# A change to a kernel

A Trainium2 kernel in Tile for eight cores. Each change is traced through the code before it is run; then its result is given, and at the end why.

## The inputs

From the reference program:

~~~python
D_MODEL = 1024
BATCH = 1
SEQ = 256
DEPTH = 2
CHUNK = 64
SSM_WIDTH = D_MODEL // 2
SSM_GROUP = 16
SSM_GROUPS = SSM_WIDTH // SSM_GROUP
SSM_STATE = 64
DT_MIN = 1e-3
DT_MAX = 1e-1
ATT_WIDTH = D_MODEL // 2
ATT_HEAD_DIM = 64
ATT_HEADS = ATT_WIDTH // ATT_HEAD_DIM
LEFT_CHUNKS = 8
BAND = (LEFT_CHUNKS + 1) * CHUNK
MAX_REL = 128
N_REL = 2 * MAX_REL + 1
D_FF = ((8 * D_MODEL // 3 + 127) // 128) * 128
IN_WIDTH = SSM_WIDTH + 3 * ATT_WIDTH + 2 * D_MODEL
RMS_EPS = 1e-6
MASK_VALUE = -1e30
kernel_name = "hybrid_s5_chunkattn_macaron_sandwich"
_drawn_inputs = setup_float32
def setup_float32(seed: int = 0) -> dict:
    key = jax.random.key(0)
    ks = jax.random.split(key, 20)
    f32 = jnp.float32
    L, G, P, H = DEPTH, SSM_GROUPS, SSM_STATE, SSM_GROUP
    def nrm(k, shape, scale):
        return jax.random.normal(k, shape, f32) * scale
    x = jax.random.normal(ks[0], (BATCH, SEQ, D_MODEL), f32)
    norm_gains = 1.0 + nrm(ks[1], (L, 6, D_MODEL), 0.05)
    ffn_w_gate = nrm(ks[2], (L, 2, D_MODEL, D_FF), D_MODEL ** -0.5)
    ffn_w_up = nrm(ks[3], (L, 2, D_MODEL, D_FF), D_MODEL ** -0.5)
    ffn_w_down = nrm(ks[4], (L, 2, D_FF, D_MODEL), D_FF ** -0.5)
    w_in = nrm(ks[5], (L, D_MODEL, IN_WIDTH), D_MODEL ** -0.5)
    lam_re = -0.5 + nrm(ks[6], (L, G, P), 0.01)
    lam_im = jnp.pi * jnp.arange(P, dtype=f32) + nrm(ks[7], (L, G, P), 0.01)
    log_dt = math.log(DT_MIN) + jax.random.uniform(ks[8], (L, G), f32) * (math.log(DT_MAX) - math.log(DT_MIN))
    b_re = nrm(ks[9], (L, G, P, H), (2 * H) ** -0.5)
    b_im = nrm(ks[10], (L, G, P, H), (2 * H) ** -0.5)
    c_re = nrm(ks[11], (L, G, H, P), P ** -0.5)
    c_im = nrm(ks[12], (L, G, H, P), P ** -0.5)
    d_skip = nrm(ks[13], (L, G, H), 1.0)
    w_glu_val = nrm(ks[14], (L, SSM_WIDTH, SSM_WIDTH), SSM_WIDTH ** -0.5)
    w_glu_gate = nrm(ks[15], (L, SSM_WIDTH, SSM_WIDTH), SSM_WIDTH ** -0.5)
    w_out_ssm = nrm(ks[16], (L, SSM_WIDTH, D_MODEL), SSM_WIDTH ** -0.5)
    rel_bias = nrm(ks[17], (L, ATT_HEADS, N_REL), 0.1)
    w_out_att = nrm(ks[18], (L, ATT_WIDTH, D_MODEL), ATT_WIDTH ** -0.5)
    w_o = nrm(ks[19], (L, D_MODEL, D_MODEL), D_MODEL ** -0.5)
    return {"x": x, "norm_gains": norm_gains, "ffn_w_gate": ffn_w_gate,
            "ffn_w_up": ffn_w_up, "ffn_w_down": ffn_w_down, "w_in": w_in,
            "lam_re": lam_re, "lam_im": lam_im, "log_dt": log_dt,
            "b_re": b_re, "b_im": b_im, "c_re": c_re, "c_im": c_im,
            "d_skip": d_skip, "w_glu_val": w_glu_val, "w_glu_gate": w_glu_gate,
            "w_out_ssm": w_out_ssm, "rel_bias": rel_bias, "w_out_att": w_out_att,
            "w_o": w_o}
def setup_float32(seed=0):
    import zlib
    import numpy as np
    out = dict(_drawn_inputs(seed))
    spreads = {}
    factors = {}
    for name, (base, spread) in spreads.items():
        noise = np.random.default_rng([zlib.crc32(name.encode()), seed]).standard_normal(out[name].shape)
        drawn = base * np.exp(spread * noise) if base else spread * noise
        out[name] = __import__('jax').numpy.asarray(drawn.astype(out[name].dtype))
    for name, factor in factors.items():
        out[name] = (out[name] * factor).astype(out[name].dtype)
    return out
def setup_inputs():
    return {k: jnp.asarray(v).astype(jnp.bfloat16) for k, v in setup_float32(0).items()}
~~~

## The kernel

This version passes the check below. Lines that stand in the diff are not repeated here, as marked.

~~~python
import math
import numpy as np
import concourse.bass as bass
import concourse.tile as tile
from concourse import mybir
from concourse.masks import make_identity
ALL = ("core_a", "core_b", "hbm")
RG = [list(range(8))]
L = 2
NCH = 2
# ... lines 11 to 16 stand in the diff
I32 = mybir.dt.int32
A = mybir.AluOpType
F = mybir.ActivationFunctionType
X = mybir.AxisListType.X
EPS = 1e-6
MASK = -1e30
TWO_PI = 2.0 * math.pi
GELU_C = math.sqrt(2.0 / math.pi)
def input_shard_spec():
    return {
        "ffn_w_gate": (None, None, None, ALL),
        "ffn_w_up": (None, None, None, ALL),
        "ffn_w_down": (None, None, ALL, None),
        "lam_re": (None, ALL, None),
        "lam_im": (None, ALL, None),
        "log_dt": (None, ALL),
        "b_re": (None, ALL, None, None),
        "b_im": (None, ALL, None, None),
        "c_re": (None, ALL, None, None),
        "c_im": (None, ALL, None, None),
        "d_skip": (None, ALL, None),
        "w_glu_val": (None, None, ALL),
        "w_glu_gate": (None, None, ALL),
        "w_out_ssm": (None, None, ALL),
        "rel_bias": (None, ALL, None),
        "w_out_att": (None, None, ALL),
        "w_o": (None, ALL, None),
    }
def kernel(tc, ins, outs):
    nc = tc.nc
    out = outs[0]
    with (
        tc.sbuf_pool(name="const", bufs=1) as cp,
        tc.sbuf_pool(name="wts", bufs=1) as wp,
        tc.sbuf_pool(name="work", bufs=2) as sp,
        tc.sbuf_pool(name="xch", bufs=2) as xp,
        tc.psum_pool(name="psum", bufs=1) as pp,
    ):
        V, S, G, PE = nc.vector, nc.scalar, nc.gpsimd, nc.tensor
        def ps(tag, shape, dt, bufs):
            return pp.tile(shape, dt, name=tag, tag=tag, bufs=bufs)
        def ps_gu(shape, dt=F32):
            return ps("gu", shape, dt, 3)
        def ps_dn(shape, dt=F32):
# ... lines 61 to 80 stand in the diff
        V.tensor_copy(
            dt4[:].rearrange("a (g p) -> a g p", g=2), dtr[:].unsqueeze(2).to_broadcast([4, 2, 64])
        )
        WG, WU, WD = {}, {}, {}
        def load_ffn(l, f):
            g = wp.tile([128, KT, 352], BF, name=f"wg{l}{f}")
            u = wp.tile([128, KT, 352], BF, name=f"wu{l}{f}")
# ... lines 88 to 95 stand in the diff
            WG[l, f], WU[l, f], WD[l, f] = g, u, d
        WIN, WGLU, WSSM, WATT, WO = {}, {}, {}, {}, {}
        def load_mix(l):
            w = wp.tile([128, KT, 512], BF, name=f"win{l}")
            src = ins["w_in"][l].rearrange("(k p) n -> p k n", p=128)
            for dst, off, n in ((0, 0, 64), (64, 1536, 64), (128, 512, 64), (192, 1024, 64), (256, 2048, 128), (384, 3072, 128)):
                nc.sync.dma_start(out=w[:, :, dst : dst + n], in_=src[:, :, bass.ds(pid * n + off, n)])
            WIN[l] = w
# ... lines 104 to 151 stand in the diff
            yf = y0[:].bitcast(F32)
            a = sp.tile([128, n], F32, name="rs_a")
            V.scalar_tensor_tensor(a[:], yf, -0.703952253, yf, op0=A.mult, op1=A.mult)
            w = sp.tile([128, n], F32, name="rs_w")
            V.tensor_tensor(w[:], a[:], x_ps, op=A.mult)
            y = sp.tile([128, n], F32, name="rs_y")
            V.scalar_tensor_tensor(y[:], w[:], 0.703952253 * 2.38924456, yf, op0=A.add, op1=A.mult)
            return y
        def mean_sq(sq):
            ms = ps_sm([128, TO])
            for k in range(KT):
                PE.matmul(ms[:], onesd[:], sq[:, k * TO : (k + 1) * TO], start=(k == 0), stop=False)
            PE.matmul(ms[:], onesd[:], epst[:], start=False, stop=True)
            return ms
        def bc_feat(v):
# ... lines 167 to 177 stand in the diff
            S.activation(sq[:], xc.rearrange("p k i -> p (k i)"), F.Square)
            xg = sp.tile([128, KT, TO], F32, name="xg")
            G.tensor_tensor(xg[:], xc, bc_feat(gains[:, l, n, :]), op=A.mult)
            ms = mean_sq(sq)
# ... lines 182 to 261 stand in the diff
            S.activation(mag[:], lrdt[:], F.Exp)
            V.tensor_tensor(tn[:], li, dtv[:], op=A.mult)
            V.tensor_scalar(tn[:], tn[:], 1.0 / TWO_PI, None, op0=A.mult)
            MG = 12582912.0
            V.tensor_scalar(tr[:], tn[:], MG, MG, op0=A.add, op1=A.subtract)
            V.tensor_tensor(tn[:], tn[:], tr[:], op=A.subtract)
# ... lines 268 to 293 stand in the diff
            V.tensor_tensor(ni[:], mag[:], s1[:], op=A.mult)
            V.tensor_tensor(t1[:], lr, lr, op=A.mult)
            V.tensor_tensor(t2[:], li, li, op=A.mult)
            V.tensor_tensor(den[:], t1[:], t2[:], op=A.add)
            V.reciprocal(den[:], den[:])
            V.tensor_tensor(t1[:], nr[:], lr, op=A.mult)
            V.tensor_tensor(t2[:], ni[:], li, op=A.mult)
            V.tensor_tensor(t1[:], t1[:], t2[:], op=A.add)
            V.tensor_tensor(fre[:], t1[:], den[:], op=A.mult)
            V.tensor_tensor(t1[:], ni[:], lr, op=A.mult)
# ... lines 304 to 316 stand in the diff
            b16 = lambda v: v.unsqueeze(2).to_broadcast([128, 4, 16])
            V.tensor_tensor(u1[:], braw[:, :, 0, :], b16(fre[:]), op=A.mult)
            V.tensor_tensor(u2[:], braw[:, :, 1, :], b16(fim[:]), op=A.mult)
            V.tensor_tensor(bb[:, 0], u1[:], u2[:], op=A.subtract)
            V.tensor_tensor(u1[:], braw[:, :, 1, :], b16(fre[:]), op=A.mult)
            V.tensor_tensor(u2[:], braw[:, :, 0, :], b16(fim[:]), op=A.mult)
            V.tensor_tensor(bb[:, 1], u1[:], u2[:], op=A.add)
            bex = cp.tile([128, L, 2, 2, 128], BF, name="bex")
            G.memset(bex[:], 0.0)
            for j in range(2):
                for g in range(2):
                    o = j * 32 + g * 16
                    for l in range(L):
                        V.tensor_copy(
# ... lines 331 to 345 stand in the diff
                    PE.transpose(pb[:, q, :], bex[:, l, q // 2, q % 2, :], ident[:])
# ... lines 347 to 364 stand in the diff
            cs = slice(c * TC, (c + 1) * TC)
            def proj(dst, col):
                for k in range(KT):
                    PE.matmul(dst, w[:, k, col : col + 128], h[:, k], start=(k == 0), stop=(k == KT - 1))
            puv = ps_gu([128, TC])
            proj(puv[:], 0)
            uv = sp.tile([128, TC], BF, name="uv")
            S.copy(uv[:], puv[:])
            pqk = ps_gu([128, TC])
            proj(pqk[:], 128)
            S.mul(qT[l][0:64, cs], pqk[0:64, :], 0.125)
            V.tensor_copy(kT[l][0:64, cs], pqk[64:128, :])
# ... lines 377 to 391 stand in the diff
                init = 0.0 if c == 0 else zprev[l][:, ri, j, TC - 1 : TC]
                V.tensor_tensor_scan(
                    z[:, ri, j, :], mag[:, 2 * l + j : 2 * l + j + 1].to_broadcast([128, TC]), ww[:, ri, j, :],
                    init, op0=A.mult, op1=A.add,
                )
            zprev[l] = z
# ... lines 398 to 408 stand in the diff
            tg = sp.tile([128, 2, TC], BF, name="tg")
            S.activation(tg[:], pg[:], F.Tanh, scale=0.5)
            nk = (c + 1) * TC
            sc = ps_dn([128, T])
            PE.matmul(sc[:, 0:nk], qT[l][:, cs], kT[l][:, 0:nk], start=True, stop=False)
            for kb in range(c + 1):
                dt_ = DT0 if kb == c else DT1
                PE.matmul(sc[:, kb * TC : (kb + 1) * TC], dt_[:, l, :], flip[:], start=False, stop=(kb == c))
            nm = sp.tile([128, 1], F32, name="nm")
            V.tensor_reduce(nm[:], sc[:, 0:nk], axis=X, op=A.max, negate=True)
            pr = sp.tile([128, T], BF, name="pr")
            rsum = sp.tile([128, 1], F32, name="rsum")
            S.activation(pr[:, 0:nk], sc[:, 0:nk], F.Exp, bias=nm[:], accum_out=rsum[:])
            rin = sp.tile([128, 1], F32, name="rin")
            V.reciprocal(rin[:], rsum[:])
            V.tensor_scalar(pr[:, 0:nk], pr[:, 0:nk], rin[:], None, op0=A.mult)
            ppt = ps_sm([128, NCH, 128], BF)
            for kb in range(c + 1):
                PE.transpose(ppt[:, kb, :], pr[:, kb * 128 : (kb + 1) * 128], ident[:])
            pT = sp.tile([128, NCH, 128], BF, name="pT")
            V.tensor_copy(pT[:, 0 : c + 1, :], ppt[:, 0 : c + 1, :])
# ... lines 430 to 437 stand in the diff
            for j in range(2):
                seq += [(0, zc, 0, j), (1, zc, 1, j), (1, zs, 0, j), (2, zs, 1, j)]
            for i, (v_, zz, ri, j) in enumerate(seq):
                PE.matmul(py[:], CT[:, l, v_, j, :], zz[:, ri, j, :], start=False, stop=(i == 7))
            g1 = sp.tile([64, TC], F32, name="g1")
            S.activation(g1[:], py[0:64, :], F.Square)
# ... lines 444 to 469 stand in the diff
            V.tensor_tensor(mg[:], ma[:], mb[:], op=A.add)
            return rs_tokens([(WO[l][:, :], mg[:])], c, 0.125)
        load_mix(0)
        load_ffn(0, 1)
# ... lines 474 to 508 stand in the diff
~~~

## The check

Each version is built for the chip and then run in the instruction-level simulator with its race detector on. The run must end, and the outputs must be finite and agree with the reference within bounds. A version can fail by a data race, a semaphore race, a deadlock, NaN or inf, wrong values, a read of memory that it has not written, or a refusal by the build. The simulator fills memory that was never written with NaN and refuses most reads of bytes that still belong to an earlier tile. Tile gives a tile its slot at its first write; tiles of one tag take their slots in the order in which the code first writes them, while other ready work may be reordered; a deadlock over slots is found when the kernel is built. The race detector takes semaphore waits and drains, with what follows from them, as order. Queue order serves between TensorE's matmuls and transposes, except in the row-tile case below; on another engine it does not order a compute instruction's write after an earlier compute instruction's read, whatever the distance. It also counts as data races, when nothing orders them, two engines on one PSUM bank and 32-partition quadrant, reads included; two matmuls from different row tiles of one tiling mode into one bank and quadrant; and two Pool instructions in which different Q7 cores both read or both write the same 16 partitions, the cores being counted from each operand's start partition. A wait on an engine's compute instruction covers its earlier compute instructions. Most reads of SBUF or PSUM bytes last written under another tensor's name are refused, padding included.

## Change 1, to the kernel above

~~~diff
--- before.py
+++ after.py
@@ -11,6 +11,7 @@
 T = 256
 TC = T // NCH
 TO = TC // 8
+NEX = 48
 KT = 8
 BF = mybir.dt.bfloat16
 F32 = mybir.dt.float32
@@ -61,20 +62,15 @@
             return ps("dn", shape, dt, 2)
         def ps_sm(shape, dt=F32):
             return ps("sm", shape, dt, 3)
-        pid = nc.sync.partition_id()
-        xin = cp.tile([NCH * TO, 1024], BF, name="xin")
-        xr = ins["x"].rearrange("b (c r i) d -> b c r i d", c=NCH, r=8)
+        xall = cp.tile([128, NCH, 1024], BF, name="xall")
         for c in range(NCH):
-            nc.sync.dma_start(
-                out=xin[c * TO : (c + 1) * TO, :],
-                in_=xr[0, c, bass.ds(pid, 1), :, :].rearrange("r i d -> (r i) d"),
-            )
-        rows = cp.tile([128, 128], BF, name="rows")
+            nc.sync.dma_start(out=xall[:, c, :], in_=ins["x"][0, c * TC : (c + 1) * TC, :])
+        grow = cp.tile([96, 128], BF, name="grow")
+        S.dma_start(out=grow[:], in_=ins["norm_gains"].rearrange("l n (k p) -> (l n k) p", p=128))
+        rows = cp.tile([16, 128], BF, name="rows")
         V.memset(rows[:], 0.0)
-        S.dma_start(out=rows[0:96, :], in_=ins["norm_gains"].rearrange("l n (k p) -> (l n k) p", p=128))
-        S.dma_start(out=rows[96:100, :], in_=ins["lam_re"].rearrange("l (j g) p -> (l j) (g p)", g=2))
-        S.dma_start(out=rows[100:104, :], in_=ins["lam_im"].rearrange("l (j g) p -> (l j) (g p)", g=2))
-        S.dma_start(out=rows[104:106, 0:64], in_=ins["d_skip"].rearrange("l g h -> l (g h)"))
+        S.dma_start(out=rows[0:4, :], in_=ins["lam_re"].rearrange("l (j g) p -> (l j) (g p)", g=2))
+        S.dma_start(out=rows[4:8, :], in_=ins["lam_im"].rearrange("l (j g) p -> (l j) (g p)", g=2))
         dtr = cp.tile([4, 2], BF, name="dtr")
         S.dma_start(out=dtr[:], in_=ins["log_dt"].rearrange("l (j g) -> (l j) g", g=2))
         dt4 = cp.tile([4, 128], BF, name="dt4")
@@ -88,8 +84,9 @@
             d = wp.tile([128, 3, 1024], BF, name=f"wd{l}{f}")
             gs = ins["ffn_w_gate"][l, f].rearrange("(k p) n -> p k n", p=128)
             us = ins["ffn_w_up"][l, f].rearrange("(k p) n -> p k n", p=128)
-            nc.sync.dma_start(out=g[:], in_=gs)
-            nc.sync.dma_start(out=u[:], in_=us)
+            for t_, s_ in ((g, gs), (u, us)):
+                for k in (0, 4):
+                    nc.sync.dma_start(out=t_[:, k : k + 4, :], in_=s_[:, k : k + 4, :])
             ds_ = ins["ffn_w_down"][l, f]
             nc.sync.dma_start(out=d[:, 0:2, :], in_=ds_[0:256, :].rearrange("(k p) n -> p k n", p=128))
             nc.sync.dma_start(out=d[0:96, 2, :], in_=ds_[256:352, :])
@@ -104,48 +101,52 @@
             wg = wp.tile([128, 4, 128], BF, name=f"wglu{l}")
             ws = wp.tile([128, 4, 128], BF, name=f"wssm{l}")
             wa = wp.tile([128, 4, 128], BF, name=f"watt{l}")
-            for r in range(8):
-                sl = slice(r * 16, (r + 1) * 16)
-                rs = slice(r * 64, (r + 1) * 64)
-                for t_, col, nm, n in ((wg, 0, "w_glu_val", 64), (wg, 64, "w_glu_gate", 64), (ws, 0, "w_out_ssm", 128), (wa, 0, "w_out_att", 128)):
-                    nc.sync.dma_start(
-                        out=t_[sl, :, col : col + n],
-                        in_=ins[nm][l, rs, :].rearrange("(a p) n -> p a n", p=16),
-                    )
+            for t_, col, nm, n in ((wg, 0, "w_glu_val", 64), (wg, 64, "w_glu_gate", 64), (wa, 0, "w_out_att", 128), (ws, 0, "w_out_ssm", 128)):
+                nc.sync.dma_start(out=t_[:, :, col : col + n], in_=ins[nm][l].rearrange("(q a) n -> q a n", a=4))
             WGLU[l], WSSM[l], WATT[l] = wg, ws, wa
             wo = wp.tile([128, 1024], BF, name=f"wo{l}")
             nc.sync.dma_start(out=wo[:], in_=ins["w_o"][l])
             WO[l] = wo
         load_ffn(0, 0)
+        pid = nc.sync.partition_id()
+        xin = cp.tile([NCH * TO, 1024], BF, name="xin")
+        xr = ins["x"].rearrange("b (c r i) d -> b c r i d", c=NCH, r=8)
+        for c in range(NCH):
+            nc.sync.dma_start(
+                out=xin[c * TO : (c + 1) * TO, :],
+                in_=xr[0, c, bass.ds(pid, 1), :, :].rearrange("r i d -> (r i) d"),
+            )
+        rbs = cp.tile([L, 512], BF, name="rbs")
+        nc.sync.dma_start(out=rbs[:, 0:257], in_=ins["rel_bias"].rearrange("l o n -> (l o) n"))
+        nc.sync.dma_start(out=rows[8:10, 0:64], in_=ins["d_skip"].rearrange("l g h -> l (g h)"))
+        braw = cp.tile([128, 4, 2, 16], BF, name="braw")
+        craw = cp.tile([64, L, 2, 64], BF, name="craw")
+        for ri, nm in enumerate(("b_re", "b_im")):
+            nc.sync.dma_start(out=braw[:, :, ri, :], in_=ins[nm].rearrange("l (j g) p h -> (g p) (l j) h", g=2))
+        for ri, nm in enumerate(("c_re", "c_im")):
+            nc.sync.dma_start(out=craw[:, :, ri, :], in_=ins[nm].rearrange("l g h p -> (g h) l p"))
         ident = cp.tile([128, 128], BF, name="ident")
         make_identity(nc, ident[:])
-        flip = cp.tile([128, 128], BF, name="flip")
-        G.memset(flip[:], 0.0)
-        G.affine_select(
-            out=flip[:], in_=flip[:], compare_op=A.not_equal, fill=1.0, base=-127, pattern=[[1, 128]], channel_multiplier=1
-        )
         onesd = cp.tile([128, 128], BF, name="onesd")
         V.memset(onesd[:], 1.0 / 1024.0)
         epst = cp.tile([128, TO], BF, name="epst")
         hi = float(np.frombuffer((np.frombuffer(np.float32(16.0 * EPS).tobytes(), dtype=np.uint32) & 0xFFFF0000).astype(np.uint32).tobytes(), dtype=np.float32)[0])
         V.memset(epst[0:64, :], hi)
         V.memset(epst[64:128, :], 16.0 * EPS - hi)
+        gains = cp.tile([128, L, 6, KT], F32, name="gains")
+        pg_ = ps_sm([128, 96], BF)
+        PE.transpose(pg_[:], grow[:], ident[0:96, 0:96])
+        vg = pg_[:].rearrange("p (l n k) -> p l n k", l=L, n=6)
+        V.tensor_copy(gains[:], vg)
         xT = cp.tile([128, NCH, KT, TO], F32, name="xT")
-        pxt = ps_sm([128, KT, NCH * TO], BF)
-        for k in range(KT):
-            PE.transpose(pxt[:, k, :], xin[:, k * 128 : (k + 1) * 128], ident[0 : NCH * TO, 0 : NCH * TO])
-        V.tensor_copy(xT[:], pxt[:].rearrange("p k (c i) -> p c k i", c=NCH))
-        vec = cp.tile([128, 128], F32, name="vec")
-        pv = ps_sm([128, 128], BF)
-        PE.transpose(pv[:], rows[:], ident[:])
-        V.tensor_copy(vec[:], pv[:])
-        gains = cp.tile([128, L, 6, KT], F32, name="gains")
-        vg = vec[:, 0:96].rearrange("p (l n k) -> p l n k", l=L, n=6)
-        V.tensor_copy(gains[:], vg)
-        for n in (1, 5):
-            V.tensor_scalar(gains[:, :, n, :], vg[:, :, n, :], 0.5, None, op0=A.mult)
-        pdt = ps_sm([128, 4], BF)
-        PE.transpose(pdt[:], dt4[:], ident[0:4, 0:4])
+        HT = [cp.tile([128, 8, KT * TO], BF, name=f"HT{c}") for c in range(NCH)]
+        RCV = [[cp.tile([128, 8, KT * TO // 2], BF, name=f"RCV{c}{i}") for i in range(2)] for c in range(NCH)]
+        MXS = [cp.tile([128, 4, TC], BF, name=f"MXS{c}") for c in range(NCH)]
+        MXA = [cp.tile([128, 4, TC], BF, name=f"MXA{c}") for c in range(NCH)]
+        ZGA = [cp.tile([128, 4, TC], BF, name=f"ZGA{c}") for c in range(NCH)]
+        shared = [t[:] for g_ in (HT, MXS, MXA, ZGA, RCV[0], RCV[1]) for t in g_]
+        used = []
+        flip = cp.tile([128, 128], BF, name="flip")
         def rsqrt_small(x_ps, n):
             y0 = sp.tile([128, n], I32, name="rs_y0")
             V.tensor_scalar(y0[:], x_ps.bitcast(I32), -0.5, float(0x5F1FFFF9), op0=A.mult, op1=A.add)
@@ -167,11 +168,39 @@
             return v.unsqueeze(2).to_broadcast([128, KT, TO])
         def bc_tok(v):
             return v.unsqueeze(1).to_broadcast([128, KT, TO])
-        def exchange(kind, dst, src, c, **kw):
-            with tc.collective(replica_groups=RG, shared_outs=[dst], sems=1, stream=c) as cc:
-                (recv,) = cc.sems
-                inc = cc.remote_dma_broadcast_einops(dst, src, remote_sem=recv, **{kind: kw["pat"]}, sizes=kw.get("sizes"))
-                cc.wait_inc(recv, inc, acquire=[dst])
+        def exchange(kind, dst, src, pat, sizes=None):
+            recv = cc.sems[len(used)]
+            used.append(recv)
+            inc = cc.remote_dma_broadcast_einops(dst, src, remote_sem=recv, **{kind: pat}, sizes=sizes)
+            cc.wait_inc(recv, inc, acquire=[dst])
+        def first(c):
+            xc = xall[:, c, :]
+            junk = sp.tile([128, 1024], BF, name="junk", tag="ww")
+            ss = sp.tile([128, 1], F32, name="ss")
+            S.activation(junk[:], xc, F.Square, accum_out=ss[:])
+            V.tensor_scalar(ss[:], ss[:], 1.0 / 1024.0, EPS, op0=A.mult, op1=A.add)
+            r = rsqrt_small(ss[:], 1)
+            xn = sp.tile([128, 1024], BF, name="xn", tag="z")
+            V.tensor_scalar(xn[:], xc, r[:], None, op0=A.mult)
+            h0 = xp.tile([128, KT, TC], BF, name="hT", bufs=4)
+            for q in range(2):
+                pt = ps_dn([128, 4, 128], BF)
+                for k in range(4):
+                    kk = q * 4 + k
+                    PE.transpose(pt[:, k, :], xn[:, kk * 128 : (kk + 1) * 128], ident[:])
+                if q == 0:
+                    V.tensor_tensor(h0[:, 0:4, :], pt[:], gains[:, 0, 0, 0:4].unsqueeze(2).to_broadcast([128, 4, TC]), op=A.mult)
+                else:
+                    for k in range(4):
+                        S.mul(h0[:, 4 + k, :], pt[:, k, :], gains[:, 0, 0, 4 + k : 5 + k])
+            return h0
+        def own_x():
+            pxt = ps_sm([128, KT, NCH * TO], BF)
+            for k in range(KT):
+                PE.transpose(pxt[:, k, :], xin[:, k * 128 : (k + 1) * 128], ident[0 : NCH * TO, 0 : NCH * TO])
+            V.tensor_copy(xT[:], pxt[:].rearrange("p k (c i) -> p c k i", c=NCH))
+            for n in (1, 5):
+                V.tensor_scalar(gains[:, :, n, :], gains[:, :, n, :], 0.5, None, op0=A.mult)
         def pre(l, n, c):
             xc = xT[:, c]
             sq = sp.tile([128, KT * TO], BF, name="sq2")
@@ -182,80 +211,87 @@
             r = rsqrt_small(ms[:], TO)
             hs = xp.tile([128, KT, TO], BF, name="hs")
             V.tensor_tensor(hs[:], xg[:], bc_tok(r[:]), op=A.mult)
-            hT = xp.tile([128, 8, KT * TO], BF, name="hT", bufs=4)
-            exchange("repeat", hT[:], hs[:].rearrange("p k i -> p (k i)"), c, pat="R p f -> S p R f")
-            return hT[:].rearrange("p r (k i) -> p k r i", k=KT)
+            exchange("repeat", HT[c][:], hs[:].rearrange("p k i -> p (k i)"), pat="R p f -> S p R f")
+            return HT[c][:].rearrange("p r (k i) -> p k r i", k=KT)
         def post(l, n, c, recv):
+            HF = KT * TO // 2
             f = ps_sm([128, KT * TO])
-            for r in range(8):
-                PE.matmul(f[:], ident[:], recv[:, r, :], start=(r == 0), stop=(r == 7))
             sq = sp.tile([128, KT * TO], BF, name="sq1")
-            S.activation(sq[:], f[:], F.Square)
             fg = sp.tile([128, KT, TO], F32, name="fg")
-            V.tensor_tensor(fg[:], f[:].rearrange("p (k i) -> p k i", k=KT), bc_feat(gains[:, l, n, :]), op=A.mult)
+            for hb in range(2):
+                fs = f[:, hb * HF : (hb + 1) * HF]
+                for r in range(8):
+                    PE.matmul(fs, ident[:], recv[hb][:, r, :], start=(r == 0), stop=(r == 7))
+                S.activation(sq[:, hb * HF : (hb + 1) * HF], fs, F.Square)
+                ks = slice(hb * 4, hb * 4 + 4)
+                V.tensor_tensor(
+                    fg[:, ks, :], fs.rearrange("p (k i) -> p k i", k=4),
+                    gains[:, l, n, ks].unsqueeze(2).to_broadcast([128, 4, TO]), op=A.mult,
+                )
             ms = mean_sq(sq)
             r1 = rsqrt_small(ms[:], TO)
             t = sp.tile([128, KT, TO], F32, name="tn")
             V.tensor_tensor(t[:], fg[:], bc_tok(r1[:]), op=A.mult)
             V.tensor_tensor(xT[:, c], xT[:, c], t[:], op=A.add)
         def rs_tokens(lhs_list, c, scale):
-            snd = xp.tile([128, 8, KT, TO], BF, name="snd")
+            nl = len(lhs_list)
             for hb in range(2):
                 d = ps_dn([128, 4, TC])
                 for m in range(4):
                     col = (hb * 4 + m) * 128
                     for i, (w, rhs) in enumerate(lhs_list):
-                        PE.matmul(d[:, m, :], w[:, col : col + 128], rhs, start=(i == 0), stop=(i == len(lhs_list) - 1))
-                o_ = snd[:, :, hb * 4 : hb * 4 + 4, :]
+                        PE.matmul(d[:, m, :], w[:, col : col + 128], rhs, start=(i == 0), stop=(i == nl - 1))
+                snd = xp.tile([128, 8, 4, TO], BF, name=f"snd{hb}")
                 i_ = d[:].rearrange("p k (s i) -> p s k i", s=8)
-                if hb == 0:
-                    S.mul(o_, i_, scale)
-                else:
-                    V.tensor_scalar(o_, i_, scale, None, op0=A.mult)
-            rcv = xp.tile([128, 8, KT * TO], BF, name="rcv", bufs=2)
-            exchange("rearrange", rcv[:], snd[:].rearrange("p s k i -> p s (k i)"), c, pat="R p S f -> S p R f")
-            return rcv
+                S.mul(snd[:, 0:4], i_[:, 0:4], scale)
+                V.tensor_scalar(snd[:, 4:8], i_[:, 4:8], scale, None, op0=A.mult)
+                exchange("rearrange", RCV[c][hb][:], snd[:].rearrange("p s k i -> p s (k i)"), pat="R p S f -> S p R f")
+            return RCV[c]
         def ffn(l, f, c, h):
             wg, wu, wd = WG[l, f], WU[l, f], WD[l, f]
-            gp = ps_gu([128, 3, TC])
-            up = ps_gu([128, 3, TC])
-            mt = [(0, 128), (128, 128), (256, 96)]
-            for dst, w in ((gp, wg), (up, wu)):
-                for m, (o, n) in enumerate(mt):
+            hid = sp.tile([128, 3, TC], BF, name="hid")
+            for m, (o, n) in enumerate([(0, 128), (128, 128), (256, 96)]):
+                gu = ps_gu([128, 2, TC])
+                for q, w in enumerate((wg, wu)):
                     for k in range(KT):
-                        PE.matmul(dst[0:n, m, :], w[:, k, o : o + n], h[:, k], start=(k == 0), stop=(k == KT - 1))
-            th = sp.tile([128, 3, TC], BF, name="th")
-            ga = sp.tile([128, 3, TC], F32, name="ga")
-            hid = sp.tile([128, 3, TC], BF, name="hid")
-            for m0, m1, n in ((0, 2, 128), (2, 3, 96)):
-                S.activation(th[0:n, m0:m1], gp[0:n, m0:m1], F.Tanh, scale=0.5)
-                V.scalar_tensor_tensor(ga[0:n, m0:m1], th[0:n, m0:m1], 1.0, gp[0:n, m0:m1], op0=A.add, op1=A.mult)
-                V.tensor_tensor(hid[0:n, m0:m1], ga[0:n, m0:m1], up[0:n, m0:m1], op=A.mult)
+                        PE.matmul(gu[0:n, q, :], w[:, k, o : o + n], h[:, k], start=(k == 0), stop=(k == KT - 1))
+                th = sp.tile([128, TC], BF, name="th")
+                S.activation(th[0:n], gu[0:n, 0], F.Tanh, scale=0.5)
+                ga = sp.tile([128, TC], F32, name="ga")
+                V.scalar_tensor_tensor(ga[0:n], th[0:n], 1.0, gu[0:n, 0], op0=A.add, op1=A.mult)
+                V.tensor_tensor(hid[0:n, m], ga[0:n], gu[0:n, 1], op=A.mult)
             return rs_tokens([(wd[0:n, k, :], hid[0:n, k, :]) for k, n in enumerate((128, 128, 96))], c, 0.5)
         BT = cp.tile([128, L, 4, 128], BF, name="BT")
         CT = cp.tile([128, L, 3, 2, 128], BF, name="CT")
         cosT = cp.tile([128, L, 2, T], F32, name="cosT")
         sinT = cp.tile([128, L, 2, T], F32, name="sinT")
-        nsinT = cp.tile([128, L, 2, T], F32, name="nsinT")
         mag = cp.tile([128, 4], F32, name="mag")
         DG = cp.tile([128, L, 128], BF, name="DG")
         DT0 = cp.tile([128, L, 128], BF, name="DT0")
         DT1 = cp.tile([128, L, 128], BF, name="DT1")
         def setup_att():
             rb = nc.dram_tensor("rb_pad", [L, 512], BF)
-            rbs = cp.tile([L, 512], BF, name="rbs")
-            S.dma_start(out=rbs[:, 0:257], in_=ins["rel_bias"].rearrange("l o n -> (l o) n"))
+            G.memset(flip[:], 0.0)
+            G.affine_select(
+                out=flip[:], in_=flip[:], compare_op=A.not_equal, fill=1.0, base=-127, pattern=[[1, 128]], channel_multiplier=1
+            )
             V.tensor_copy(rbs[:, 257:512], rbs[:, 256:257].to_broadcast([L, 255]))
-            S.dma_start(out=rb[:, :], in_=rbs[:])
+            nc.sync.dma_start(out=rb[:, :], in_=rbs[:])
             for l in range(L):
                 base = rb[l]
                 for dst, off in ((DT0, 1), (DT1, 129)):
-                    S.dma_start(out=dst[:, l, :], in_=bass.AP(base.tensor, base.offset + off, [[1, 128], [1, 128]]))
+                    nc.sync.dma_start(out=dst[:, l, :], in_=bass.AP(base.tensor, base.offset + off, [[1, 128], [1, 128]]))
             V.memset(DT0[0:64, :, 0:64], MASK)
         def setup_ssm():
+            pdt = ps_sm([128, 4], BF)
+            PE.transpose(pdt[:], dt4[:], ident[0:4, 0:4])
+            vec = cp.tile([128, 16], F32, name="vec")
+            pv = ps_sm([128, 16], BF)
+            PE.transpose(pv[:], rows[:], ident[0:16, 0:16])
+            V.tensor_copy(vec[:], pv[:])
             dtv = cp.tile([128, 4], F32, name="dtv")
             S.activation(dtv[:], pdt[:], F.Exp)
-            lr, li = vec[:, 96:100], vec[:, 100:104]
+            lr, li = vec[:, 0:4], vec[:, 4:8]
             tm = lambda nm: cp.tile([128, 4], F32, name=nm)
             lrdt, tn, tr = tm("lrdt"), tm("tn_"), tm("tr_")
             V.tensor_tensor(lrdt[:], lr, dtv[:], op=A.mult)
@@ -268,26 +304,25 @@
             it = cp.tile([128, T], F32, name="iot")
             G.iota(it[:], pattern=[[1, T]], base=0, channel_multiplier=0, allow_small_or_imprecise_dtypes=True)
             c1, s1 = tm("c1"), tm("s1")
+            hpi = cp.tile([128, 1], F32, name="hpi")
+            V.memset(hpi[:], 0.5 * math.pi)
+            TP = TWO_PI * (1 - 1e-7)
             for l in range(L):
+                E = (V, G)[l]
+                turns = sp.tile([128, 2, T], F32, name="turns", tag="p1")
                 for j in range(2):
                     q = l * 2 + j
-                    turns = sp.tile([128, T], F32, name="turns", tag="p1")
-                    V.tensor_scalar(turns[:], it[:], tn[:, q : q + 1], None, op0=A.mult)
-                    rnd = sp.tile([128, T], F32, name="rnd", tag="p2")
-                    V.tensor_scalar(rnd[:], turns[:], MG, MG, op0=A.add, op1=A.subtract)
-                    fr = sp.tile([128, T], F32, name="fr", tag="ww")
-                    V.tensor_tensor(fr[:], turns[:], rnd[:], op=A.subtract)
-                    S.activation(sinT[:, l, j, :], fr[:], F.Sin, scale=TWO_PI * (1 - 1e-7))
-                    tu2 = sp.tile([128, T], F32, name="tu2", tag="p1")
-                    V.tensor_scalar(tu2[:], fr[:], 0.25, None, op0=A.add)
-                    rn2 = sp.tile([128, T], F32, name="rn2", tag="p2")
-                    V.tensor_scalar(rn2[:], tu2[:], MG, MG, op0=A.add, op1=A.subtract)
-                    fr2 = sp.tile([128, T], F32, name="fr2", tag="z")
-                    V.tensor_tensor(fr2[:], tu2[:], rn2[:], op=A.subtract)
-                    S.activation(cosT[:, l, j, :], fr2[:], F.Sin, scale=TWO_PI * (1 - 1e-7))
-                    G.tensor_scalar(nsinT[:, l, j, :], sinT[:, l, j, :], -1.0, None, op0=A.mult)
-                    V.tensor_copy(c1[:, q : q + 1], cosT[:, l, j, 1:2])
-                    V.tensor_copy(s1[:, q : q + 1], sinT[:, l, j, 1:2])
+                    E.tensor_scalar(turns[:, j], it[:], tn[:, q : q + 1], None, op0=A.mult)
+                rnd = sp.tile([128, 2, T], F32, name="rnd", tag="p2")
+                E.tensor_scalar(rnd[:], turns[:], MG, MG, op0=A.add, op1=A.subtract)
+                fr = sp.tile([128, 2, T], F32, name="fr", tag="ww")
+                E.tensor_tensor(fr[:], turns[:], rnd[:], op=A.subtract)
+                S.activation(sinT[:, l], fr[:], F.Sin, scale=TP)
+                fa = sp.tile([128, 2, T], F32, name="fa", tag="z")
+                E.tensor_scalar(fa[:], fr[:], 0.0, None, op0=A.abs_max)
+                S.activation(cosT[:, l], fa[:], F.Sin, scale=-TP, bias=hpi[:])
+                V.tensor_copy(c1[:, 2 * l : 2 * l + 2], cosT[:, l, :, 1])
+                V.tensor_copy(s1[:, 2 * l : 2 * l + 2], sinT[:, l, :, 1])
             nr, ni, den, t1, t2, fre, fim = (tm(n) for n in ("nr", "ni", "den", "t1", "t2", "fre", "fim"))
             V.tensor_tensor(nr[:], mag[:], c1[:], op=A.mult)
             V.tensor_scalar(nr[:], nr[:], -1.0, None, op0=A.add)
@@ -304,13 +339,6 @@
             V.tensor_tensor(t2[:], nr[:], li, op=A.mult)
             V.tensor_tensor(t1[:], t1[:], t2[:], op=A.subtract)
             V.tensor_tensor(fim[:], t1[:], den[:], op=A.mult)
-            braw = cp.tile([128, 4, 2, 16], BF, name="braw")
-            for ri, nm in enumerate(("b_re", "b_im")):
-                for l in range(L):
-                    S.dma_start(
-                        out=braw[:, 2 * l : 2 * l + 2, ri, :],
-                        in_=ins[nm][l].rearrange("(j g) p h -> (g p) j h", g=2),
-                    )
             bb = cp.tile([128, 2, 4, 16], F32, name="bb")
             u1 = cp.tile([128, 4, 16], F32, name="u1")
             u2 = cp.tile([128, 4, 16], F32, name="u2")
@@ -331,15 +359,18 @@
                             bex[g * 64 : (g + 1) * 64, l, :, j, o : o + 16],
                             bb[g * 64 : (g + 1) * 64, :, 2 * l + j, :],
                         )
-            cex = cp.tile([128, L, 2, 2, 128], BF, name="cex")
-            G.memset(cex[:], 0.0)
-            for ri, nm in enumerate(("c_re", "c_im")):
-                for l in range(L):
-                    for g in range(4):
-                        S.dma_start(
-                            out=cex[g * 16 : (g + 1) * 16, l, ri, g // 2, (g % 2) * 64 : (g % 2) * 64 + 64],
-                            in_=ins[nm][l, g],
-                        )
+            cmask = cp.tile([64, 4], BF, name="cmask")
+            G.memset(cmask[:], 1.0)
+            G.affine_select(out=cmask[:], in_=cmask[:], compare_op=A.is_ge, fill=0.0, base=0, pattern=[[-16, 4]], channel_multiplier=1)
+            G.affine_select(out=cmask[:], in_=cmask[:], compare_op=A.is_ge, fill=0.0, base=15, pattern=[[16, 4]], channel_multiplier=-1)
+            cex = cp.tile([128, L, 2, 4, 64], BF, name="cex")
+            G.memset(cex[64:128], 0.0)
+            for l in range(L):
+                for ri in range(2):
+                    G.tensor_tensor(
+                        cex[0:64, l, ri], craw[:, l, ri, :].unsqueeze(1).to_broadcast([64, 4, 64]),
+                        cmask[:].unsqueeze(2).to_broadcast([64, 4, 64]), op=A.mult,
+                    )
             for l in range(L):
                 pb = ps_sm([128, 4, 128], BF)
                 for q in range(4):
@@ -347,18 +378,18 @@
                 V.tensor_copy(BT[:, l], pb[:])
                 pc = ps_sm([128, 4, 128], BF)
                 for q in range(4):
-                    PE.transpose(pc[:, q, :], cex[:, l, q // 2, q % 2, :], ident[:])
+                    PE.transpose(pc[:, q, :], cex[:, l, q // 2, (q % 2) * 2 : (q % 2) * 2 + 2, :].rearrange("c g p -> c (g p)"), ident[:])
                 V.tensor_copy(CT[:, l, 0], pc[:, 0:2, :])
                 V.tensor_scalar(CT[:, l, 1], pc[:, 2:4, :], -1.0, None, op0=A.mult)
                 V.tensor_scalar(CT[:, l, 2], pc[:, 0:2, :], -1.0, None, op0=A.mult)
-                V.tensor_scalar(DG[:, l, :], ident[:], vec[:, 104 + l : 105 + l], None, op0=A.mult)
+                V.tensor_scalar(DG[:, l, :], ident[:], vec[:, 8 + l : 9 + l], None, op0=A.mult)
         kT = [cp.tile([128, T], BF, name=f"kT{l}") for l in range(L)]
         VV = [cp.tile([128, NCH, 128], BF, name=f"VV{l}") for l in range(L)]
         qT = [cp.tile([128, T], BF, name=f"qT{l}") for l in range(L)]
         for l in range(L):
             G.memset(kT[l][64:128, :], 0.0)
             G.memset(qT[l][64:128, :], 0.0)
-            G.memset(VV[l][:, :, 0:64], 0.0)
+            G.memset(VV[l][:, :, 64:128], 0.0)
         zprev = {}
         def mixer(l, c, h):
             w = WIN[l]
@@ -377,15 +408,15 @@
             bu = ps_gu([128, 2, 2, TC])
             for q in range(4):
                 PE.matmul(bu[:, q // 2, q % 2, :], BT[:, l, q, :], uv[:], start=True, stop=True)
-            co, si, ns = cosT[:, l, :, cs], sinT[:, l, :, cs], nsinT[:, l, :, cs]
+            co, si = cosT[:, l, :, cs], sinT[:, l, :, cs]
+            b4 = lambda v: v.unsqueeze(1).to_broadcast([128, 2, 2, TC])
             p1 = sp.tile([128, 2, 2, TC], F32, name="p1")
             p2 = sp.tile([128, 2, 2, TC], F32, name="p2")
-            for ri in range(2):
-                V.tensor_tensor(p1[:, ri], bu[:, ri], co, op=A.mult)
-                V.tensor_tensor(p2[:, ri], bu[:, ri], (ns, si)[ri], op=A.mult)
+            V.tensor_tensor(p1[:], bu[:], b4(co), op=A.mult)
+            V.tensor_tensor(p2[:], bu[:], b4(si), op=A.mult)
             ww = sp.tile([128, 2, 2, TC], F32, name="ww")
             G.tensor_tensor(ww[:, 0], p1[:, 0], p2[:, 1], op=A.add)
-            V.tensor_tensor(ww[:, 1], p1[:, 1], p2[:, 0], op=A.add)
+            V.tensor_tensor(ww[:, 1], p1[:, 1], p2[:, 0], op=A.subtract)
             z = sp.tile([128, 2, 2, TC], F32, name="z")
             for q in range(4):
                 ri, j = q // 2, q % 2
@@ -398,11 +429,11 @@
             zc = sp.tile([128, 2, 2, TC], BF, name="zc")
             zs = sp.tile([128, 2, 2, TC], BF, name="zs")
             for ri in range(2):
-                V.tensor_tensor(zc[:, ri], z[:, ri], co, op=A.mult)
                 G.tensor_tensor(zs[:, ri], z[:, ri], si, op=A.mult)
+            V.tensor_tensor(zc[:], z[:], b4(co), op=A.mult)
             pvt = ps_sm([128, 128], BF)
             PE.transpose(pvt[:], uv[:], ident[:])
-            S.mul(VV[l][:, c, 64:128], pvt[:, 64:128], 4.0)
+            S.mul(VV[l][:, c, 0:64], pvt[:, 64:128], 4.0)
             pg = ps_gu([128, 2, TC])
             proj(pg[:, 0, :], 256)
             proj(pg[:, 1, :], 384)
@@ -430,8 +461,14 @@
             po = ps_sm([128, 128])
             for kb in range(c + 1):
                 PE.matmul(po[:], VV[l][:, kb, :], pT[:, kb, :], start=(kb == 0), stop=(kb == c))
-            mix = xp.tile([128, TC], BF, name="mix")
-            V.tensor_copy(mix[64:128, :], po[64:128, :])
+            mxa = xp.tile([64, TC], BF, name="mxa")
+            V.tensor_copy(mxa[:], po[0:64, :])
+            exchange("repeat", MXA[c][:], mxa[:], pat="R (p a) f -> S (R p) a f", sizes={"a": 4})
+            pyb = ps_sm([128, TC])
+            for a in range(4):
+                PE.matmul(pyb[:], WATT[l][:, a, :], MXA[c][:, a, :], start=(a == 0), stop=(a == 3))
+            mb = sp.tile([128, TC], F32, name="mb")
+            V.scalar_tensor_tensor(mb[:], tg[:, 1, :], 1.0, pyb[:], op0=A.add, op1=A.mult)
             py = ps_sm([128, TC])
             PE.matmul(py[:], DG[:, l, :], uv[:], start=True, stop=False)
             seq = []
@@ -444,26 +481,20 @@
             V.scalar_tensor_tensor(g1[:], g1[:], 1.0 / 0.044715, py[0:64, :], op0=A.add, op1=A.mult)
             g2 = sp.tile([64, TC], F32, name="g2")
             S.activation(g2[:], g1[:], F.Tanh, scale=GELU_C * 0.044715)
-            V.scalar_tensor_tensor(mix[0:64, :], g2[:], 1.0, py[0:64, :], op0=A.add, op1=A.mult)
-            mixa = xp.tile([128, 8, TC], BF, name="mixa", bufs=2)
-            exchange("repeat", mixa[:], mix[:], c, pat="R (a p) f -> S (R p) a f", sizes={"p": 16})
+            mxs = xp.tile([64, TC], BF, name="mxs")
+            V.scalar_tensor_tensor(mxs[:], g2[:], 1.0, py[0:64, :], op0=A.add, op1=A.mult)
+            exchange("repeat", MXS[c][:], mxs[:], pat="R (p a) f -> S (R p) a f", sizes={"a": 4})
             pgl = ps_sm([128, TC])
             for a in range(4):
-                PE.matmul(pgl[:], WGLU[l][:, a, :], mixa[:, a, :], start=(a == 0), stop=(a == 3))
+                PE.matmul(pgl[:], WGLU[l][:, a, :], MXS[c][:, a, :], start=(a == 0), stop=(a == 3))
             tgl = sp.tile([64, TC], F32, name="tgl")
             S.activation(tgl[:], pgl[64:128, :], F.Tanh, scale=0.25)
             zg = xp.tile([64, TC], BF, name="zg")
             V.scalar_tensor_tensor(zg[:], tgl[:], 1.0, pgl[0:64, :], op0=A.add, op1=A.mult)
-            zga = xp.tile([128, 4, TC], BF, name="zga", bufs=2)
-            exchange("repeat", zga[:], zg[:], c, pat="R (a p) f -> S (R p) a f", sizes={"p": 16})
-            pyb = ps_sm([128, TC])
-            for a in range(4):
-                PE.matmul(pyb[:], WATT[l][:, a, :], mixa[:, 4 + a, :], start=(a == 0), stop=(a == 3))
-            mb = sp.tile([128, TC], F32, name="mb")
-            V.scalar_tensor_tensor(mb[:], tg[:, 1, :], 1.0, pyb[:], op0=A.add, op1=A.mult)
+            exchange("repeat", ZGA[c][:], zg[:], pat="R (p a) f -> S (R p) a f", sizes={"a": 4})
             pya = ps_sm([128, TC])
             for a in range(4):
-                PE.matmul(pya[:], WSSM[l][:, a, :], zga[:, a, :], start=(a == 0), stop=(a == 3))
+                PE.matmul(pya[:], WSSM[l][:, a, :], ZGA[c][:, a, :], start=(a == 0), stop=(a == 3))
             ma = sp.tile([128, TC], F32, name="ma")
             V.scalar_tensor_tensor(ma[:], tg[:, 0, :], 1.0, pya[:], op0=A.add, op1=A.mult)
             mg = sp.tile([128, TC], BF, name="mg")
@@ -474,35 +505,42 @@
         load_ffn(1, 0)
         load_mix(1)
         load_ffn(1, 1)
-        h = [pre(0, 0, c) for c in range(NCH)]
-        setup_ssm()
-        setup_att()
-        for l in range(L):
-            rc = [ffn(l, 0, c, h[c]) for c in range(NCH)]
-            for c in range(NCH):
-                post(l, 1, c, rc[c])
-                h[c] = pre(l, 2, c)
-            rc = [mixer(l, c, h[c]) for c in range(NCH)]
-            for c in range(NCH):
-                post(l, 3, c, rc[c])
-                h[c] = pre(l, 4, c)
-            rc = [ffn(l, 1, c, h[c]) for c in range(NCH)]
-            for c in range(NCH):
-                post(l, 5, c, rc[c])
-                if l + 1 < L:
-                    h[c] = pre(l + 1, 0, c)
-        for c in range(NCH):
+        def network():
+            h = [first(c) for c in range(NCH)]
+            own_x()
+            for l in range(L):
+                for c in range(NCH):
+                    rc = ffn(l, 0, c, h[c])
+                    post(l, 1, c, rc)
+                    h[c] = pre(l, 2, c)
+                if l == 0:
+                    setup_ssm()
+                    setup_att()
+                for c in range(NCH):
+                    rc = mixer(l, c, h[c])
+                    post(l, 3, c, rc)
+                    h[c] = pre(l, 4, c)
+                for c in range(NCH):
+                    rc = ffn(l, 1, c, h[c])
+                    post(l, 5, c, rc)
+                    if l + 1 < L:
+                        h[c] = pre(l + 1, 0, c)
+                    else:
+                        finish(c)
+        def finish(c):
             xb = xp.tile([128, KT * TO], BF, name="hs")
             V.tensor_copy(xb[:], xT[:, c].rearrange("p k i -> p (k i)"))
-            xa = xp.tile([128, 8, KT * TO], BF, name="hT", bufs=4)
-            exchange("repeat", xa[:], xb[:], c, pat="R p f -> S p R f")
-            xk = xa[:].rearrange("p r (k i) -> p k r i", k=KT)
-            po = ps_dn([TC, KT, 128], BF)
-            xd = sp.tile([128, KT, TC], BF, name="xd")
-            V.tensor_copy(xd[:].rearrange("p k (r i) -> p k r i", r=8), xk)
-            for k in range(KT):
-                PE.transpose(po[:, k, :], xd[:, k, :], ident[:])
-            ot = sp.tile([TC, KT * 128], BF, name="ot")
-            S.copy(ot[:, 0:512], po[:, 0:4, :].rearrange("t k d -> t (k d)"))
-            V.tensor_copy(ot[:, 512:1024], po[:, 4:8, :].rearrange("t k d -> t (k d)"))
+            exchange("repeat", HT[c][:], xb[:], pat="R p f -> S p R f")
+            xk = HT[c][:].rearrange("p r (k i) -> p k r i", k=KT)
+            xd = sp.tile([128, KT, TC], BF, name="xd", tag="p1")
+            ot = sp.tile([TC, KT * 128], BF, name="ot", tag="p2")
+            for q, e in ((0, S.copy), (1, V.tensor_copy)):
+                po = ps_dn([TC, 4, 128], BF)
+                e(xd[:, q * 4 : q * 4 + 4, :].rearrange("p k (r i) -> p k r i", r=8), xk[:, q * 4 : q * 4 + 4])
+                for k in range(4):
+                    PE.transpose(po[:, k, :], xd[:, q * 4 + k, :], ident[:])
+                e(ot[:, q * 512 : q * 512 + 512], po[:].rearrange("t k d -> t (k d)"))
             nc.sync.dma_start(out=out[0, c * TC : (c + 1) * TC, :], in_=ot[:])
+        with tc.collective(replica_groups=RG, shared_outs=shared, sems=NEX) as cc:
+            network()
+            assert len(used) == NEX, len(used)
~~~

### Trace

1. Hunks in order.
- `NEX = 48`.
- `xall`, `grow` and a 16-row `rows` replace the 128-row `rows`; `xin` and `pid` move below.
- `load_ffn` splits two DMAs.
- `wg/wa/ws` load as `(q a) n -> q a n`.
- `rbs`, `braw`, `craw` load early; `gains` comes from `grow`.
- Shared tiles `HT`, `RCV`, `MXS`, `MXA`, `ZGA` appear.
- `exchange` uses one collective with 48 semaphores.
- `first` and `own_x` are new; `post` and `rs_tokens` run in halves; `ffn` uses one `gu` tile per m.
- The sine tables are rewritten (l=1 on Pool), `nsinT` is dropped, and `cex` is built by mask.
- `VV` halves swap, and the mixer exchanges MXA, MXS and ZGA separately.
- `network` and `finish` reorder the loops.

2. Does `assert len(used) == NEX` hold? Per layer and chunk: `ffn` 0 gives 2 (hb=0,1), `pre(l,2)` 1, the mixer MXA+MXS+ZGA 3 plus 2 in `rs_tokens`, `pre(l,4)` 1, `ffn` 1 gives 2, and `pre(l+1,0)` or `finish` 1. That is 12, times 2 chunks and 2 layers: 48. `first` does no exchange. The first trip uses `cc.sems[0]`, the last `cc.sems[47]`. Each semaphore serves one exchange, so no later increment can satisfy an earlier wait. `cc` is a closure variable bound before `network()` runs.

3. Can a peer overwrite `HT[c]` while this core still reads it? Per-exchange handshakes are gone. `HT[0]` is filled by `pre(0,2,0)` and refilled by `pre(0,4,0)`. A peer's second send follows its `post(0,3,0)`, whose matmuls read `RCV[0][0]` and `RCV[0][1]` after waiting for all eight senders. This core's `snd` depends on `mg`, hence on `ma`, `mb`, `tg` (from `pg`), and through `pya` and `pyb` on `uv` and `pqk`. All `proj` reads of `h` therefore precede its send. For the ffns, `snd` needs all three `hid[:, m]`, so every `h[:, k]` read is done. The chain of waits orders it, up to `finish`.

4. `RCV[c][hb]`: `post(l,1,c)` reads it, and the mixer's `rs_tokens` refills it. A peer gets there only after the `HT` of `pre(l,2,c)` has come from every core. This core's `hs` comes from `xT`, which needs `fg`, both halves of `f`, and so all 16 matmuls on `recv`. The same holds for mixer to ffn 1 (`pre(l,4)`) and ffn 1 to the next ffn 0 (`pre(l+1,0)`). `MXA`, `MXS` and `ZGA` are refilled once, in layer 1, after the `RCV` and `HT` rounds that follow their layer-0 reads. The first remote writes go to const tiles with no earlier owner, declared in `shared_outs`.

5. Do the mixed channels line up with the weights? `R (p a) f -> S (R p) a f`, a=4: source row p*4+a of core R lands at partition q=16R+p, slot a, so global channel 64R+4p+a = 4q+a. The weights put row 4q+a at partition q, slot a. R=0, p=0, a=3 gives channel 3; R=7, p=15, a=3 gives 511. The Trainium skill's DMA page warns of SBUF patterns whose later dims step partitions. Here the source's 64 rows in order match the destination's [16, 4, TC] order, so no such pattern is forced; the helper's lowering is not printed. The old pattern also split the partition dimension.

6. Attention halves: `pvt[:, 64:128]` goes to `VV[l][:, c, 0:64]`, zeros to 64:128, so `po` rows 0:64 hold the result, and `mxa` copies `po[0:64, :]`. These agree.

7. `first`: the tokens of `xall[:, c, :]` are c*128+0..127. The other order is (r i) with r*16+i, the same. `ss/1024 + EPS` matches `mean_sq`, whose `epst` term is 64*16*EPS/1024 = EPS. `gains[:, 0, 0, :]` is untouched by the later halving of n=1 and 5, which `own_x` does before any `post`. `pt` is 1 KiB in a dn slot. `S.mul` with a [128,1] scale is a per-partition scale, which ScalarE takes.

8. PSUM: are two groups in one bank a hazard? In `post`, hb=1 starts a group in the bank of `f` after hb=0 ended. The Trainium skill's PSUM page says `first_mm` clears bits over the bank, not data, and the hb=0 group has no later matmul. In `gu`, q=1 starts after q=0 has stopped. Reads by Scalar and Vector and the next PE writes are on one tile, and same-bank pairs of engines within a tile are serialized. Sizes: `gu` 1 KiB, `bu` 2 KiB, `d` 2 KiB; 3+2+3 slots give 8 banks.

9. Halved output: `snd{hb}` [128,8,4,16], Scalar writes s 0:4, Vector 4:8; all is written before the send. `f` columns hb*64 + k*16 + i restore k = hb*4 + k. `gains[:, l, n, ks]` matches.

10. Sines: `fr` is in [-0.5, 0.5]. cos(2πf) = sin(π/2 − 2π|f|), given by `scale=-TP`, `bias=hpi`; the argument stays in [-π/2, π/2]. Pool runs l=1: all operands are SBUF, and the scalar `tn[:, q:q+1]` is fp32. `abs_max` on Pool is an elementwise ALU op; the Trainium skill does not say it is barred. `ww[:, 1]` = p1 − bu0*si equals the old p1 + bu0*(−si). `b4` gives three free dims, which the instruction takes.

11. `cex`: row r=16g+h keeps group g, since `cmask` needs p−16g ≥ 0 and 15+16g−p ≥ 0. Rows 64:128 are zeroed. The flat position g*64+p equals the old one. Different Pool instructions write disjoint rows, so no core pair writes the same bytes. In `braw`, (l j) merges, as l's step 4096 is 2*2048, and (g p) merges with g step 1024 = 64*16. In `craw`, (g h) merges likewise.

12. `rows`: the memset precedes the DMAs to 0:4, 4:8 and 8:10, and `vec[:, 8 + l]` reads d_skip with zeros above 64. `rbs` is loaded before its copy. `flip`, `DT0`, `BT` and `CT` are written in the setups, called before the first `mixer`. `pid` precedes `load_mix(0)`.

13. Slots: `junk`, `fr` and `ww` are each 2 KiB; so are `xn`/`fa`/`z`, `turns`/`xd` and `rnd`/`ot`. `z` of chunk 0 is needed only through chunk 1, within two slots. In the mixer, `pyb` waits for MXA with `py` behind it; MXA depends only on earlier tiles, so no cycle forms. SBUF growth is small against what `nsinT` and the old receive tiles free.

14. Weighing: no fault was found. The riskiest access is a peer's write into a reused `HT[c]` or `RCV[c][hb]` without a new handshake; `cc.wait_inc(recv, inc, acquire=[dst])` on the alternating rounds closes it. Residual doubt lies in the unprinted lowering of the `(p a)` exchange, and in 48 semaphores in one collective. The forecast is a pass.

Verdict before the run: it passes the check (chance of passing: 75 in 100).

### Result

The version was refused by the build.

~~~text
AssertionError: tensor_scalar on nc.gpsimd: op0=abs_max and op1=bypass must each be one of bypass, add, subtract, mult, max, min, is_equal, is_gt, is_ge, is_le, is_lt, the Pool engine's TENSOR_SCALAR op set (neuron-cc: NCC_IXCG966 "Instruction engine check failed (Pool)"; a bit-vector op pair is a Vector-engine-only form there, NCC_IBIR766). not_equal and the bit-vector ops run on nc.vector.tensor_scalar; divide, pow, mod and abs_max on neither engine's tensor_scalar
~~~

## Trying a fix

The build refuses a `tensor_scalar` on `nc.gpsimd` whose `op0` is `abs_max`. With `E = (V, G)[l]`, the line `E.tensor_scalar(fa[:], fr[:], 0.0, None, op0=A.abs_max)`, which change 1 added, runs on Pool at l=1. Step 10 of the trace let that operation through. The message also says that `abs_max` is legal on neither engine's `tensor_scalar`, so moving the line to Vector is no cure, and the l=0 call on V has the same fault. A repair can supply |f| on both engines from listed operations. Since 2·max(f, 0) − f equals |f|, a `tensor_scalar` with `max` and `mult`, then a `tensor_tensor` with `subtract`, as `fr` already uses, suffices. No other printed line uses `abs_max`; the other `E.tensor_scalar` calls use `mult`, or `add` with `subtract`, all listed.

~~~diff
--- before.py
+++ after.py
@@ -320,5 +320,6 @@
                 S.activation(sinT[:, l], fr[:], F.Sin, scale=TP)
                 fa = sp.tile([128, 2, T], F32, name="fa", tag="z")
-                E.tensor_scalar(fa[:], fr[:], 0.0, None, op0=A.abs_max)
+                E.tensor_scalar(fa[:], fr[:], 0.0, 2.0, op0=A.max, op1=A.mult)
+                E.tensor_tensor(fa[:], fa[:], fr[:], op=A.subtract)
                 S.activation(cosT[:, l], fa[:], F.Sin, scale=-TP, bias=hpi[:])
                 V.tensor_copy(c1[:, 2 * l : 2 * l + 2], cosT[:, l, :, 1])
~~~

Both operations of the new `tensor_scalar` are in the message's list. For f above zero the pair gives 2f − f = f exactly, otherwise 0 − f, so the cosine argument stays in [-π/2, π/2]. No tile or slot is added, and the in-place subtract reads and writes the same partitions. The main risk is a second fault hidden by the refusal: another build rule, or the order of remote writes in the single collective with 48 semaphores. A pass is more likely than not. Chance of passing: 68 in 100.

The patched version passed the check.

The run confirms that the `max`/`mult` pair and the `tensor_tensor` subtract build on both engines and that the values agree within the check's bounds; the patched version was not run on a chip. It tests no hunk of change 1 alone. The patch cures the fault for the check and keeps the l=1 sine work on Pool. It gives up only the single-instruction absolute value; no printed line needs the same mending.

## Why change 1 failed

What decides the case is a build rule on the instruction form: a `tensor_scalar` may carry only operations in the op set of its engine. The rule comes from the build's message. Before the change no absolute value was taken: the cosine argument came from adding 0.25 to `fr` and removing the rounded part, with `add` and `subtract` in `V.tensor_scalar` and a `tensor_tensor` subtract.

On a chip. The build refuses this version, so no program exists and nothing reaches a chip.

The trace in hindsight. Step 10 went wrong. It reached the right line and let it through because the operation is elementwise and no rule against it had been met. Legality on one engine and in one instruction form was assumed from that absence. The printed code gave grounds for doubt: `abs_max` appears nowhere in the printed lines of the passing kernel, and `(V, G)[l]` sends it to two engines, so it was new there on both. The mathematics that the step checked, the argument range and `hpi`, was sound, and the patched version still rests on it.

Step 11 gives a false reason when it says "Different Pool instructions write disjoint rows": the four `G.tensor_tensor` calls all write `cex[0:64]`, in different columns, and the memset and both `affine_select` calls write all of `cmask`. No two cores meet there because these operands all start at partition 0.

Step 13 is wrong on SBUF: `HT`, `RCV`, `MXS`, `MXA` and `ZGA` take 14 KiB per partition and `xall` another 4 KiB, while `nsinT` (4 KiB) and the old `rcv`, `mixa` and `zga` (10 KiB) free only 14 KiB. Neither slip bears on the refusal. Step 14 ranked only the exchanges as residual doubt and left the new operation out.

To carry over. When a change introduces an ALU op that the passing kernel never used, or routes a `tensor_scalar` to Pool through an engine variable, check the op for each engine it can reach; absolute value can be had from allowed ops, as 2·max(x, 0) − x through a `tensor_scalar` with `max` and `mult` and a `tensor_tensor` subtract.
